# A change to a kernel

A Trainium2 kernel in raw Bass. Each change is traced through the code before it is run; then its result is given, and at the end why.

## The inputs

From the reference program:

~~~python
D_MODEL = 1024
BATCH = 1
SEQ = 256
DEPTH = 1
HEAD_DIM = 64
N_DIFF_HEADS = D_MODEL // 2 // (2 * HEAD_DIM)
DIFF_WIDTH = N_DIFF_HEADS * 2 * HEAD_DIM
N_DIL_HEADS = D_MODEL // 2 // HEAD_DIM
DIL_WIDTH = N_DIL_HEADS * HEAD_DIM
MIX_WIDTH = DIFF_WIDTH + DIL_WIDTH
DIL_PATTERNS = ((128, 1), (512, 4), (2048, 16))
N_BUCKETS = 32
REL_MAX_DIST = 1024
Q_BLOCK = 128
N_EXPERTS = 16
EC_K = 2
D_FF = 256 * ((8 * D_MODEL // 3 + 255) // 256)
NORM_EPS = 1e-6
SUBLN_EPS = 1e-5
NEG = -1e30
DEPTH_2 = 2
GRID_W = 64
CTX_LEN = 256
N_MIXERS = 3
ROPE_THETA = 10000.0
LN_EPS = 1e-5
RMS_EPS = 1e-6
D_FF_2 = 4 * D_MODEL
MLA_HEADS = 8
MLA_Q_RANK = 512
MLA_KV_RANK = 256
MLA_NOPE = 128
MLA_ROPE = 64
MLA_V = 128
NA_HEADS = 16
NA_HEAD_DIM = D_MODEL // NA_HEADS
NA_WIN_ROWS = 8
NA_WIN_COLS = 16
GQA_HEAD_DIM = 128
GQA_Q_HEADS = D_MODEL // GQA_HEAD_DIM
GQA_KV_HEADS = GQA_Q_HEADS // 4
GQA_GROUP = GQA_Q_HEADS // GQA_KV_HEADS
_drawn_inputs = setup_inputs
def setup_inputs(seed=0):
    out = dict(first_inputs(seed))
    for name, value in second_inputs(seed + 1).items():
        if name != "x":
            out[name + "_2"] = value
    return out
def setup_inputs(seed=0):
    import zlib
    import numpy as np
    out = dict(_drawn_inputs(seed))
    spreads = {}
    factors = {'lam_q1': 3.134,
     'lam_q2': 8.0,
     'subln_g': 4.225,
     'norm2_g': 3.586,
     'norm_f_g': 2.85,
     'mla_q_norm_2': 8.0,
     'mla_kv_norm_2': 8.0,
     'na_b_qkv_2': 8.0,
     'na_rpb_2': 8.0}
    for name, (base, spread) in spreads.items():
        noise = np.random.default_rng([zlib.crc32(name.encode()), seed]).standard_normal(out[name].shape)
        drawn = base * np.exp(spread * noise) if base else spread * noise
        out[name] = __import__('jax').numpy.asarray(drawn.astype(out[name].dtype))
    for name, factor in factors.items():
        out[name] = (out[name] * factor).astype(out[name].dtype)
    return out
~~~

## The kernel

This version passes the check below. Parts that the changes do not touch are left out, as marked.

~~~python
from contextlib import ExitStack
import numpy as np
import concourse.bass as bass
from concourse import mybir
F32 = mybir.dt.float32
ALU = mybir.AluOpType
ACT = mybir.ActivationFunctionType
AX = mybir.AxisListType
P = 128
D = 1024
KC = D // P
S = 256
# ... lines 13 to 18 left out
CAP = 2 * S // N_EXPERTS
D_FF = 2816
# ... lines 21 to 35 left out
C_ID, C_FLIP, C_MASK, C_ROPE, C_IOTA, C_ALL = 0, 128, 256, 512, 768, 800
# ... lines 37 to 80 left out
def build(nc, A):
    ctx = ExitStack()
    with nc.Block(no_gpsimd_drain=True) as block, ctx:
# ... lines 84 to 87 left out
        ps = ctx.enter_context(nc.psum_tensor("ps", [P, 8, 512], F32))
# ... lines 89 to 99 left out
        e_own = sem("moe_own")
        scp = sb("scp", [KC, 32])
        ident = cst[:, C_ID:C_ID + P]
# ... lines 103 to 245 left out
        class Pass(Run):
# ... lines 247 to 249 left out
            def part(self, i):
# ... lines 251 to 273 left out
            def ev(self, eng, on):
                for i, j in enumerate(self.jobs):
                    if j.on == on:
                        eng.wait_ge(job_done.sem, self.base + (i // self.per + 1) * self.per)
                        j.evac(self.part(i)).then_inc((job_act if on == "act" else job_dve).sem, 1)
# ... lines 279 to 310 left out
        class TurnedProducts:
# ... lines 312 to 378 left out
            def combine(self, dve, g):
# ... lines 380 to 382 left out
                def two(y):
# ... lines 384 to 404 left out
        def to_act(out, scale=1.0, bias=0.0, cols=None):
            return lambda bank: nc.scalar.activation(out, bank if cols is None else bank[:, 0:cols],
                                                     ACT.Identity, bias=bias, scale=scale)
        def to_dve(out, scale=None, bias=None, cols=None):
            def go(bank):
                b = bank if cols is None else bank[:, 0:cols]
                if scale is None and bias is None:
                    return nc.vector.tensor_copy(out, b)
                if bias is None:
                    return nc.vector.tensor_scalar(out, b, scale, None, ALU.mult)
                if scale is None:
                    return nc.vector.tensor_scalar(out, b, bias, None, ALU.add)
                return nc.vector.tensor_scalar(out, b, scale, bias, ALU.mult, ALU.add)
            return go
        def turn(i, out, scale=None, bias=None, cols=None):
            if i % 2 == 0:
                return to_act(out, 1.0 if scale is None else scale, 0.0 if bias is None else bias, cols), "act"
            return to_dve(out, scale, bias, cols), "dve"
        def transposes(n, src, dst, scale=None, bias=None):
            jobs = []
            for c in range(n):
                mms = [((P, t * P, t * P + P), src(t, c), ident, True, True, True, None) for t in range(NT)]
                ev, on = turn(c, dst(c), scale and scale(c), bias and bias(c), S)
# ... lines 428 to 431 left out
        class Attention:
# ... lines 433 to 445 left out
            def pe_units(self, pe):
                def scores(u):
                    if u >= 2:
                        pe.wait_ge(exp_done.sem, self.b["e"] + u - 1)
                    for lo, hi, lhsT, rhs, start, stop in self.units[u]["scores"]:
                        last = nc.tensor.matmul(ps[:, self.bank + u % 2, lo:hi], lhsT, rhs, start=start, stop=stop,
                                                skip_group_check=True)
                    last.then_inc(score_done.sem, 1)
                def turn_over(u):
# ... lines 455 to 458 left out
                    for t in range(nt):
                        for c in range(nk):
                            col = (c * nt + t) * P
                            last = nc.tensor.transpose(ps[:, self.bank + 2, col:col + P],
                                                       self.probs[:, u % 2, (t * nk + c) * P:(t * nk + c + 1) * P], ident)
# ... lines 464 to 491 left out
            def act_units(self, act):
                for u, unit in enumerate(self.units):
# ... lines 494 to 508 left out
            def dve_units(self, dve, own, tally):
# ... lines 510 to 517 left out
                def results(u):
# ... lines 519 to 521 left out
                    for t in range(unit["nt"]):
                        out = unit["out"](t)
                        o = 256 * (u % 2) + t * P
                        part = ps[:, self.bank + 3, o:o + out.shape[1]]
                        if unit.get("minus") is not None:
                            dve.wait_ge(out_done.sem, self.b["o"] + u)
                            last = nc.vector.scalar_tensor_tensor(out, part, inv[:, t:t + 1], out, ALU.mult, ALU.add)
                        else:
                            last = nc.vector.tensor_scalar(out, part, inv[:, t:t + 1], None, ALU.mult)
                    last.then_inc(out_done.sem, 1)
                top(0)
                for u, unit in enumerate(self.units):
# ... lines 534 to 556 left out
        class PairAttention:
# ... lines 558 to 572 left out
            def pe(self, pe, free):
                last_u = len(self.units) - 1
                def scores(u):
                    if u >= 2:
                        pe.wait_ge(self.top, 2 * (u - 1))
                    for b, lo, hi, lhsT, rhs, start, stop in self.units[u]["scores"]:
                        last = nc.tensor.matmul(ps[:, 2 * (u % 2) + b, lo:hi], lhsT, rhs, start=start, stop=stop,
                                                skip_group_check=True)
                    last.then_inc(self.scored, 1)
                def turn_over(u):
                    for b in range(2):
# ... lines 584 to 587 left out
                        for c in range(4):
                            last = nc.tensor.transpose(ps[:, 4 + i % self.TURNS, c * P:c * P + P],
                                                       self.probs[:, u % self.PROBS, b, c * P:c * P + P], ident)
                        last.then_inc(self.turned, 1)
                def times_values(j):
# ... lines 593 to 595 left out
                    for out, lhsT, rhs, start, stop in self.pairs[j]["values"](ps[:, 7, 256 * (j % 2):256 * (j % 2) + S],
                                                                               self.probsT[j % 2]):
                        last = nc.tensor.matmul(out, lhsT, rhs, start=start, stop=stop, skip_group_check=True)
# ... lines 599 to 611 left out
            def copy(self, act, u, b):
                i = 2 * u + b
                act.wait_ge(self.turned, i + 1)
                j, t = divmod(u, self.per)
# ... lines 616 to 619 left out
                return nc.scalar.activation(dst, src, ACT.Identity)
            def act(self, act):
                for u in range(len(self.units) + 1):
                    if u < len(self.units):
                        for b in range(2):
# ... lines 625 to 628 left out
                            nc.scalar.activation(probs, probs, ACT.Exp, bias=self.column(0, u, b), scale=-1.0,
# ... lines 630 to 655 left out
        class HeadPairs:
# ... lines 657 to 670 left out
            def pe(self, pe):
                n = len(self.units)
                def scores(u):
                    if u >= 2:
                        pe.wait_ge(self.exped, 2 * (u - 1))
                    for b, lo, hi, lhsT, rhs, start, stop in self.units[u]:
                        last = nc.tensor.matmul(ps[:, 2 * (u % 2) + b, lo:hi], lhsT, rhs, start=start, stop=stop,
                                                skip_group_check=True)
                    last.then_inc(self.scored, 1)
                def turn_over(u):
                    for b in range(2):
# ... lines 682 to 685 left out
                        for c in range(4):
                            last = nc.tensor.transpose(ps[:, 4 + i % self.TURNS, c * P:c * P + P],
                                                       self.probs[:, u % self.PROBS, b, c * P:c * P + P], ident)
                        last.then_inc(self.turned, 1)
                def times_values(j):
# ... lines 691 to 693 left out
                    for b in range(2):
                        for c in range(4):
                            last = nc.tensor.matmul(ps[:, 6 + j % 2, S * b:S * b + S], self.values(2 * j + b, c),
                                                    self.probsT[j % 2][:, b, c, :], start=(c == 0), stop=(c == 3),
                                                    skip_group_check=True)
# ... lines 699 to 708 left out
            def act(self, act):
                for u in range(len(self.units) + 1):
# ... lines 711 to 720 left out
                    if u >= 1:
                        j, t = divmod(u - 1, NT)
                        for b in range(2):
# ... lines 724 to 727 left out
                            nc.scalar.activation(self.probsT[j % 2][:, b, :, t * P:t * P + P],
                                                 ps[:, 4 + i % self.TURNS, :].rearrange("p (c q) -> p c q", c=4),
                                                 ACT.Identity).then_inc(self.copied, 1)
# ... lines 731 to 752 left out
        class FirstAttention:
# ... lines 754 to 767 left out
            def pe(self, pe):
                def scores(u):
# ... lines 770 to 772 left out
                    for t in range(NT):
                        for b in range(2):
                            rows = slice(HD * b, HD * b + HD)
                            last = nc.tensor.matmul(ps[:, b, t * S:t * S + S], qkT[rows, q, t * P:(t + 1) * P], qkT[rows, k, :],
                                                    start=True, stop=True, skip_group_check=True)
                    last.then_inc(self.scored, 1)
                def turn_over(u):
                    for b, i in enumerate(self.turns[u]):
# ... lines 781 to 783 left out
                        for c in range(2):
                            for t in range(NT):
                                at = t * S + c * P
                                last = nc.tensor.transpose(ps[:, 2 + i % 2, (c * NT + t) * P:(c * NT + t) * P + P],
                                                           self.probs[u % 3][:, b, at:at + P], ident)
                        last.then_inc(self.turned, 1)
                def times_values(u):
# ... lines 791 to 793 left out
                    for out, lhsT, rhs, start, stop in self.units[u]["values"](ps[:, 4 + u % 2, 0:S], self.probsT[u % 2]):
                        last = nc.tensor.matmul(out, lhsT, rhs, start=start, stop=stop, skip_group_check=True)
# ... lines 796 to 810 left out
            def act(self, act, between):
                n = len(self.units)
                for u in range(n + 1):
                    if u < n:
                        for b in range(2):
                            for t in range(NT):
# ... lines 817 to 820 left out
                                nc.scalar.activation(probs, probs, ACT.Exp, bias=self.columns(0, u, 2 * b + t, 1), scale=-1.0,
                                                     accum_out=self.columns(1, u, 2 * b + t, 1)).then_inc(self.exped, 1)
                    if u >= 1:
                        for b, i in enumerate(self.turns[u - 1]):
# ... lines 825 to 827 left out
                            nc.scalar.activation(self.probsT[(u - 1) % 2][:, b, :, :].rearrange("p c q -> p (c q)"),
                                                 ps[:, 2 + i % 2, :], ACT.Identity).then_inc(self.copied, 1)
                    between(act, u)
            def dve(self, dve):
                n = len(self.units)
                for u in range(n + 1):
# ... lines 834 to 852 left out
                    for b in range(2):
                        for t in range(NT):
                            part = self.probs[u % 3][:, b, t * S:t * S + S]
                            inv = self.columns(2, u, 2 * b + t, 1)
                            if b and unit["lam"] is not None:
                                whole = self.probs[u % 3][:, 0, t * S:t * S + S]
                                dve.wait_ge(self.scaled, 4 * u + t + 1)
                                last = nc.vector.scalar_tensor_tensor(whole, part, inv, whole, ALU.mult, ALU.add)
                            else:
                                last = nc.vector.tensor_scalar(part, part, inv, None, ALU.mult)
# ... lines 863 to 877 left out
        def rms_act(act, acts, dves, srcs, junk, at):
            for i, src in enumerate(srcs):
# ... lines 880 to 947 left out
        def plan_ada(layer, lo, hi):
            for i in range(lo, hi):
                half, k = divmod(i, KC)
# ... lines 951 to 963 left out
        def ada_jobs(layer, half, rows):
            jobs = []
            for b in range(2):
                chunk = 24 * half + 12 * b
                mms = [((P, P * c, P * c + P), rows[:, b, P * c:P * c + P], ident, True, True, True, None) for c in range(3)]
# ... lines 969 to 993 left out
        for lo, hi in ((3, 6), (6, 8), (0, 3)):
# ... lines 995 to 1033 left out
        cjobs = [Job([((P, 0, P), vrow[:, 0, :], ident, True, True, True, None)], to_dve(vcol[:, 0:P], cols=P), "dve"),
                 Job([((P, 0, V_ALL - P), vrow[0:V_ALL - P, 1, :], ident[0:V_ALL - P, 0:V_ALL - P], True, True, True, None)],
# ... lines 1036 to 1041 left out
        run_h = Run(transposes(KC, lambda t, c: h[:, t, c * P:(c + 1) * P], lambda c: hT[:, c, :],
                               scale=lambda c: vc(V_N1 + c)))
# ... lines 1044 to 1053 left out
        def value_jobs():
            jobs = []
            for n, lo in enumerate((1024, 2560)):
# ... lines 1057 to 1090 left out
        def _(sp):
# ... lines 1092 to 1099 left out
            src = bass.AP(tensor=table_dram.tensor, offset=table_dram.offset, ap=[[0, P], [1, 12 * 512]])
            sp.dma_start(table_rows, src).then_inc(t1, 16)
            sp.wait_ge(t1, 32)
            src = bass.AP(tensor=table_rows.tensor, offset=table_rows.offset + P - 1, ap=[[12 * 512 - 1, P], [512, 12], [1, WIN]])
# ... lines 1104 to 1106 left out
        def _(act):
# ... lines 1108 to 1130 left out
            nc.scalar.activation(h[:, 1, :], x[:, 1, :], ACT.Identity, scale=small[:, 1:2]).then_inc(a1.sem, a1("h1"))
            run_h.ev(act, "act")
            load_rows(rows[5:], later_loaded)
            for i, name in enumerate(("lam_q1", "lam_k1", "lam_q2", "lam_k2")):
# ... lines 1135 to 1137 left out
            nc.scalar.activation(small[:, 44:60], vcol[:, V_C:V_C + 16], ACT.Exp, scale=-1.0)\
# ... lines 1139 to 1201 left out
        def row_out(row, bank, eng):
            src = ps[:, bank, 0:ADA_W]
            return nc.scalar.activation(row, src, ACT.Identity) if eng == "act" else nc.vector.tensor_copy(row, src)
# ... lines 1205 to 1221 left out
        @block.sync
        def _(sp):
            feed(sp)
        @block.scalar
        def _(act):
            att1.act(act, between)
        @block.vector
        def _(dve):
            dve.wait_ge(win_loaded, 16)
            att1.dve(dve)
        early.close()
        gate_d = A["w_gate"].rearrange("l e k f -> (l e k) f")
        up_d = A["w_up"].rearrange("l e k f -> (l e k) f")
        down_d = A["w_down"].rearrange("l e k f -> (l e k) f")
# ... lines 1236 to 1243 stand in the diff
            return rows[:, c:c + n, :], n * D
        def mla_sources():
            dq = A["mla_w_dq_2"].rearrange("l (k p) f -> p (l k) f", p=P)
            uq = A["mla_w_uq_2"].rearrange("l (k p) f -> p (l k) f", p=P)
            return {"dq": [(dq[:, 4 * i:4 * i + 4, :], 4 * Q_RANK) for i in range(2)],
                    "dkv": [(A["mla_w_dkv_2"].rearrange("l (k p) f -> p (l k) f", p=P), KC * (KV_RANK + ROPE))],
                    "uq": [(uq[:, 2 * i:2 * i + 2, :], 2 * MLA_HEADS * (NOPE + ROPE)) for i in range(2)],
                    "ukv": [(A["mla_w_ukv_2"][0, k * P:(k + 1) * P, :], 2 * D) for k in range(2)]}
        def plan_mla(ids, *names):
            for name in names:
                if name == "o":
                    ids["o"] = plan_square(A["mla_w_o_2"].rearrange("l (k p) f -> p (l k) f", p=P))
                elif name in ("o0", "o1", "o2"):
                    lo = 3 * int(name[1])
# ... lines 1258 to 1264 left out
        def ctx_mlp_piece(w, m, q):
            if w == 1:
                rows = A["mlp_w1_2"][0, 2 * P * q:2 * P * (q + 1), bass.ds(m * D, D)]
                return rows.rearrange("(k p) f -> p k f", p=P), 2 * D
            return mlp_piece(0, 2, m * 4 + q)
        def mlp_piece(layer, w, g):
            if w == 1:
                return A["mlp_w1_2"][layer].rearrange("(k p) f -> p k f", p=P)[:, :, bass.ds(g * (2 * P), 2 * P)], KC * 2 * P
            return A["mlp_w2_2"][layer, bass.ds(g * (2 * P), 2 * P), :].rearrange("(k p) f -> p k f", p=P), 2 * D
# ... lines 1274 to 1281 left out
        def plan_expert(e):
            for i in range(PIECES):
# ... lines 1284 to 1296 left out
        for d in range(2):
            for i in range(PIECES):
# ... lines 1299 to 1332 left out
        def load_gate(eng, n, gate):
            eng.wait_ge(gate_stored, 32 if n < 2 else 64)
            eng.dma_start(gate[:, :], gate_rows[n:n + 1, :].partition_broadcast(P).rearrange("q o d -> q (o d)"))\
# ... lines 1336 to 1338 left out
        xe = sb("xe", [KC, CAP], keep)
# ... lines 1340 to 1351 left out
        ahead = sb("first_expert", [EARLY, D_FF], mid)
# ... lines 1353 to 1357 left out
        xe_ready, e_add = sem("xe_ready"), sem("moe_added")
        run_ada = Run(ada_jobs(0, 0, rows0[:, 0:2, :]) + ada_jobs(0, 1, rows0[:, 2:4, :]), (0, 1, 6, 7))
        run_m = Run(transposes(DIFF_HEADS, lambda t, c: mix[:, t, c * P:(c + 1) * P], lambda c: hT[:, c, :],
                               scale=lambda c: scol[:, c:c + 1]), (0, 1))
        def out_jobs():
            jobs = []
            for t in range(NT):
                for half in range(2):
                    mms = [((P, 0, 512), hT[:, k, t * P:(t + 1) * P], sq_at(id_out, k, 512 * half, 512 * half + 512),
                            k == 4, k == 3, False, id_out[k][0]) for k in (4, 5, 6, 7, 0, 1, 2, 3)]
                    part = x[:, t, 512 * half:512 * half + 512]
                    jobs.append(Job(mms, lambda bank, part=part: nc.vector.tensor_tensor(part, bank, part, ALU.add),
                                    "dve", [id_out[k][0] for k in (0, 3, 6)] if (t, half) == (1, 1) else ()))
            return jobs
        def turned_jobs():
            jobs = []
            for t in range(NT):
                for b in range(2):
                    mms = [((P, c * P, c * P + P), h[:, t, (4 * b + c) * P:(4 * b + c + 1) * P], ident, True, True, True, None)
                           for c in range(4)]
                    dst = hT[:, 4 * b:4 * b + 4, t * P:(t + 1) * P]
                    def ev(bank, b=b, dst=dst):
                        src = bank.rearrange("p (c s) -> p c s", c=4)
                        return nc.vector.tensor_copy(dst, src) if b else nc.scalar.activation(dst, src, ACT.Identity)
# ... lines 1382 to 1394 left out
        run_at = Run([Job([((16, t * P, t * P + P), aff[:, t, :], ident, True, True, True, None) for t in range(NT)],
                          lambda bank: nc.vector.tensor_copy(affT[0:16, :], bank[0:16, 0:S]), "dve")], (6,))
        run_st = Run([Job([((P, t * 16, t * 16 + 16), affT[0:16, t * P:(t + 1) * P], ident[0:16, 0:16], True, True, True, None)
# ... lines 1398 to 1403 left out
        def gathered(bank):
            gain = vcol[:, V_N2:V_N2 + KC].rearrange("p (c o) -> p c o", o=1).to_broadcast([P, KC, CAP])
            return nc.vector.tensor_tensor(xe[:, :, :], bank[:, 0:KC * CAP].rearrange("p (c s) -> p c s", c=KC), gain, ALU.mult)
        def first_gathered(bank):
            gain = vcol[:, V_N2:V_N2 + KC].rearrange("p (q b o) -> p q b o", b=2, o=1).to_broadcast([P, 4, 2, CAP])
            return nc.vector.tensor_tensor(xe[:, :, :].rearrange("p (q b) s -> p q b s", b=2),
# ... lines 1410 to 1414 left out
        run_g = Run([Job([((P, b * P, b * P + P), picked[:, b * P:b * P + P], ident, True, True, True, None) for b in range(2)],
# ... lines 1416 to 1467 left out
        def _(act):
# ... lines 1469 to 1503 left out
            nc.scalar.activation(picked[:, :], ps[:, 4, 0:2 * P], ACT.Identity).then_inc(a2.sem, a2("picked"))
            run_g.ev(act, "act")
        @block.vector
        def _(dve):
# ... lines 1508 to 1525 left out
            for i in (1, 4):
                part = modc[:, 0, 8 * i:8 * i + 8, :]
                link(dve, nc.vector.tensor_scalar(part, part, 1.0, None, ALU.add))
# ... lines 1529 to 1578 left out
            nc.vector.memset(small[:, 61:62], 0.0).then_inc(e_add, 2)
# ... lines 1580 to 1582 left out
        def one_plus(dve, i):
            part = modc[:, 1, 8 * i:8 * i + 8, :]
            link(dve, nc.vector.tensor_scalar(part, part, 1.0, None, ALU.add))
        ln_loaded = Count(sem("ln_loaded"))
        streams = (x, cx)
        def modulated(layer, which, s, dst, off=0):
            y = streams[s]
            return transposes(KC, lambda t, c: y[:, t, c * P:(c + 1) * P], lambda c: dst[:, c, off:off + S],
                              scale=lambda c: mod(layer, which + 1, c, s), bias=lambda c: mod(layer, which, c, s))
        def gate_jobs(layer, which, s, gB, on=None):
            jobs = []
            for half in range(2):
                mms = [((P, c * P, c * P + P), mod(layer, which, 4 * half + c, s).to_broadcast([P, P]), ident,
# ... lines 1596 to 1599 left out
        def row_jobs(col, dst):
            jobs = []
            for half in range(2):
                mms = [((P, c * P, c * P + P), vc(col + 4 * half + c).to_broadcast([P, P]), ident, True, True, False, None)
# ... lines 1604 to 1607 left out
        def load_ln(act, which, layer, lnb):
            for i, g in enumerate("gb"):
# ... lines 1610 to 1612 left out
        def gated(bank, part, gate):
            link(nc.vector, nc.vector.tensor_tensor(bank, bank, gate, ALU.mult))
            return nc.vector.scalar_tensor_tensor(part, part, ALPHA, bank, ALU.mult, ALU.add)
        def square_jobs(oT, where, s, gB):
            jobs = []
            for t in range(NT):
                for half in range(2):
                    mms = [((P, 0, 512), oT[:, k, t * P:(t + 1) * P], sq_at(where, k, 512 * half, 512 * half + 512),
                            k == 0, k == KC - 1, False, where[k][0]) for k in range(KC)]
                    part = streams[s][:, t, 512 * half:512 * half + 512]
                    gate = gB[:, 512 * half:512 * half + 512]
                    jobs.append(Job(mms, lambda bank, part=part, gate=gate: gated(bank, part, gate), "dve",
                                    sorted({n for n, _ in where.values()}) if (t, half) == (1, 1) else ()))
            return jobs
        class LatentAttention:
            def __init__(self, s, ids, buf, banks):
# ... lines 1629 to 1649 left out
                queries_turned = transposes(4, lambda t, c: cq[:, t, c * P:(c + 1) * P], lambda c: cqT[:, c, :],
                                            scale=lambda c: vc(V_QN + c))
                latents_turned = transposes(2, lambda t, c: ckv[:, t, c * P:(c + 1) * P], lambda c: ckvT[:, c, :],
                                            scale=lambda c: vc(V_KVN + c)) \
# ... lines 1654 to 1658 left out
                def spread(i, out, scale=None, cols=None):
                    if s:
                        return turn(i, out, scale, None, cols)
                    return to_act(out, 1.0 if scale is None else scale, 0.0, cols), "act"
# ... lines 1663 to 1702 left out
                if s == 0:
                    units = []
                    for j in range(MLA_HEADS // 2):
                        for t in range(NT):
                            sc = []
                            for b in range(2):
                                for n, keys in enumerate((kTc, kT)):
                                    sc.append((b, n * S, n * S + S, qT[:, 2 * j + b, t * P:(t + 1) * P], keys[:, 2 * j + b, :],
                                               n == 0, False))
                            for n, rot in enumerate((kpeTc, kpeT)):
# ... lines 1713 to 1736 left out
            def rope(self, dve, y, groups, table, t, scratch):
# ... lines 1738 to 1745 left out
                for i, (z, n) in enumerate(((x1, 0), (x2, 1), (x1, 1), (x2, 0))):
# ... lines 1747 to 1819 left out
            def tokens_dve(self, dve):
                cq, ckv, kpe, a, v = self.buf["cq"], self.buf["ckv"], self.buf["kpe"], self.a, self.v
                def invert(i, width, squares, var, root):
                    dve.wait_ge(a.sem, a.at(squares))
                    part = small[:, i:i + 2]
                    nc.vector.tensor_scalar(part, part, 1.0 / width, 1e-6, ALU.mult, ALU.add).then_inc(v.sem, v(var))
                    dve.wait_ge(a.sem, a.at(root))
                    link(dve, nc.vector.reciprocal(part, part))
# ... lines 1828 to 1878 left out
        eg = hg = hgT = ye
# ... lines 1880 to 1918 left out
        for t in range(NT):
            for half in range(2):
                mms = [((P, 0, 512), buf["hT"][:, k, t * P:(t + 1) * P], ctx_w("nv", k, 512 * half, 512), k == 0, k == KC - 1,
                        False, ids_c[f"nv{k // 2}"]) for k in range(KC)]
                def ev(bank, t=t, half=half):
                    part = slice(512 * half, 512 * half + 512)
                    return nc.vector.tensor_tensor(cx[:, t, part], bank, vbc[:, part], ALU.add)
                jobs.append(Job(mms, ev, "dve"))
        run_nv = Pass(jobs, CB, 1, nv_used)
        ca = Steps(sem("ctx_act"), ["ln_sd", "ln_sd2"])
        cv = Steps(sem("ctx_dve"), ["ln_var", "ln_done", "ln_var2", "ln_done2"])
        moe_used = sem("moe_piece_used")
        UNITS = [(2, i) for i in (3, 6, 9, 12, 15)] + [(3, i) for i in (2, 5, 8)]
        gs_ready = sem("gs_ready")
        own_ready, weighed_ready, gathered_out = \
            sem("own_ready"), sem("weighed_ready"), sem("moe_gathered")
        e_tr2 = sem("moe_tr2")
        e_exp, e_h, e_tr, e_trA, e_trV = (sem(f"moe_{n}") for n in ("exp", "h", "tr", "trA", "trV"))
# ... lines 1937 to 1969 stand in the diff
                elif i == 2 * KC + 5:
                    pe.wait_ge(e_trV, e + 1)
                c0 = 3 * (i - 2 * KC)
                for half in range(2):
                    for c in range(c0, min(c0 + 3, FCH)):
                        j = c % 4
                        if c < 16:
                            at = P * (c % 4) + 32 * (c // 4)
                        else:
                            at = P * (4 + c % 2) + 32 * ((c - 16) // 2)
                        last = nc.tensor.matmul(ps[32 * j:32 * j + 32, GATE if half else UP, :], hgT[:, at:at + 32],
                                                w[:, (c - c0) * D + 512 * half:(c - c0) * D + 512 * half + 512],
                                                start=(c < 4), stop=(c >= FCH - 4))
                last.then_inc(moe_used, 1)
# ... lines 1984 to 1989 stand in the diff
                    for t in range(NT):
                        last = nc.tensor.transpose(ps[:, 3, S + t * P:S + t * P + P],
                                                   weighed[:, t, :, :].rearrange("p j s -> p (j s)"), ident)
                    last.then_inc(gathered_out, 1)
            pe.wait_ge(gs_ready, e + 1)
            pe.wait_ge(xe_ready, e + 2)
            pe.wait_ge(e_yA, e + 1)
            pe.wait_ge(e_yV, e + 1)
            for t in range(NT):
                for half in range(2):
                    last = nc.tensor.matmul(ps[:, 2 * t + half, :], gs[:, t * P:(t + 1) * P],
# ... lines 2001 to 2023 stand in the diff
            gathered(ps[:, 3, :]).then_inc(xe_ready, 1)
            nc.vector.tensor_copy(gs[:, :], ps[:, 3, S:2 * S]).then_inc(gs_ready, 1)
            if beside:
                beside(dve)
            dve.wait_ge(moe_used, e * PIECES + PIECES)
            nc.vector.tensor_copy(ye[:, 512:1024], ps[:, GATE, :]).then_inc(e_yV, 1)
            for t in range(NT):
                dve.wait_ge(e_sc, e * 2 + (t + 2))
                nc.vector.tensor_tensor(x[:, t, :], ps[:, 2 * t:2 * t + 2, :].rearrange("p b f -> p (b f)"),
                                        x[:, t, :], ALU.add).then_inc(e_add, 1)
        @block.tensor
        def _(pe):
            def attention_front(pe):
                lat.run_q.finished(pe)
# ... lines 2038 to 2096 left out
            def straight(e):
# ... lines 2098 to 2103 left out
                def used(i):
                    if (e, i) in moe_ids:
                        released[moe_ids[e, i]] = (moe_used, e * PIECES + i + 1)
# ... lines 2107 to 2109 left out
            with pe.Fori(0, PAIRS) as m:
                for d in range(2):
                    def piece(i):
                        return slot(pairs.arrived(pe, m, pair_at[d, i]), SLOT)
                    def used(i):
                        pairs.uses(pair_at[d, i], moe_used, (LEAD + d) * PIECES + i + 1, 2 * PIECES)
                    def mlp_part(i):
# ... lines 2117 to 2121 left out
                        if d == 0:
                            if q == 0:
                                pe.wait_ge(c_added, m + 1)
                            for k in range(2):
                                for fc in range(KC):
                                    last = nc.tensor.matmul(ps[:, CB[fc // 2], S * (fc % 2):S * (fc % 2) + S],
                                                            w[:, k, fc * P:(fc + 1) * P], buf["hT"][:, 2 * q + k, :],
                                                            start=(q == 0 and k == 0 and fc % 2 == 0),
                                                            stop=(q == 3 and k == 1), skip_group_check=True)
                        else:
                            if q == 0:
                                pe.wait_ge(c_square, m * 4 + 4)
                            for t in range(NT):
                                for half in range(2):
                                    for fc in range(2):
                                        last = nc.tensor.matmul(ps[:, CB[2 * t + half], :],
# ... lines 2138 to 2140 left out
                                                                skip_group_check=True)
# ... lines 2142 to 2153 left out
        def _(pool):
# ... lines 2155 to 2157 left out
            with pool.Fori(0, N_EXPERTS) as e:
                pool.wait_ge(gathered_out, e + 1)
                nc.gpsimd.tensor_copy(chosen[:, :, :], sel[:, :, bass.ds(e + 1, 1), :].rearrange("p t o s -> p t (o s)"))
                nc.gpsimd.tensor_copy(own[:, :, 0:CAP], sel[:, :, bass.ds(e, 1), :].rearrange("p t o s -> p t (o s)"))
                nc.gpsimd.tensor_copy(own[:, :, CAP:CAP + 1], aff[:, :, bass.ds(e, 1)]).then_inc(own_ready, 1)
                pool.wait_ge(own_ready, e + 1)
                for t in range(NT):
                    mine = own[:, t, 0:CAP].rearrange("p (o s) -> p o s", o=1).to_broadcast([P, 4, CAP])
                    gate = own[:, t, CAP:CAP + 1].rearrange("p (o s) -> p o s", o=1).to_broadcast([P, 4, CAP])
                    last = nc.gpsimd.tensor_tensor(weighed[:, t, :, :], mine, gate, ALU.mult)
                last.then_inc(weighed_ready, 1)
        @block.scalar
        def _(act):
            nc.scalar.activation(small[:, 63:64], zeros[:, 0:1], ACT.Identity).then_inc(e_sc, 1)
# ... lines 2172 to 2279 left out
        def _(act):
            nc.scalar.activation(small[:, 60:61], zeros[:, 0:1], ACT.Sqrt)
            act.wait_ge(e_add, 2 * N_EXPERTS + 1)
            nc.scalar.activation(gB[:, :], x[:, 0, :], ACT.Square, accum_out=inv_f[:, 0:1]).then_inc(af.sem, af("sq0"))
            act.wait_ge(e_add, 2 * N_EXPERTS + 2)
# ... lines 2285 to 2292 left out
        def _(dve):
            link(dve, nc.vector.tensor_tensor(fold[:, 0, :], vcol[:, V_NF:V_NF + 8],
                                              modc[:, 0, 8:16, 0:1].rearrange("p c o -> p (c o)"), ALU.mult))
            dve.wait_ge(e_add, 2 * N_EXPERTS + 2)
# ... lines 2297 to 2302 left out
            for t in range(NT):
                last = nc.vector.tensor_scalar(diag[:, t, :], ident, inv_f[:, t:t + 1], None, ALU.mult)
# ... lines 2305 to 2354 left out
        def mlp(name, layer, s, ids, banks_free, input_normed, prefetch=None, beside=None, tail=None, finish=None, mixed=None):
# ... lines 2356 to 2412 left out
            def _(pe):
# ... lines 2414 to 2420 left out
                def first(g):
# ... lines 2422 to 2430 left out
                    for n in (0, 1, 6, 4, 3, 5, 2) if g == 0 else range(7):
# ... lines 2432 to 2449 left out
                        for k in range(4):
                            last = nc.tensor.matmul(ps[:, bank + b, at * P:at * P + P], lhs[:, k, :], rhs[:, k, :],
                                                    start=(k == 0), stop=(k == 3), skip_group_check=True)
                    last.then_inc(first_done.sem, 1)
                    released[ids[1, g]] = (first_done.sem, fb + g + 1)
                def product(n, g):
# ... lines 2456 to 2460 left out
                    return nc.tensor.matmul(ps[:, BANK[n], :], lhs, rhs, start=(g == 0), stop=(g == FAST - 1),
                                            skip_group_check=True)
                def plain(g, t, half):
                    w2 = slot(ids[2, g], 2 * D).rearrange("p (k f) -> p k f", k=2)
                    for fc in range(2):
                        last = nc.tensor.matmul(ps[:, LATE_BANK[t, half], :], h1(g)[:, fc, t * P:(t + 1) * P],
                                                w2[:, fc, 512 * half:512 * half + 512], start=(g == FAST and fc == 0),
                                                stop=(g == GROUPS - 1 and fc == 1), skip_group_check=True)
# ... lines 2469 to 2511 left out
            def _(act):
# ... lines 2513 to 2520 left out
                nc.scalar.activation(tokens[:, 0, :, :].rearrange("p k f -> p (k f)"), ps[:, BANK[1], :], ACT.Identity)\
# ... lines 2522 to 2525 left out
            def _(dve):
# ... lines 2527 to 2555 left out
                def combine(g):
                    bank = 2 * (g % 4)
                    b0, b1 = ps[:, bank, :], ps[:, bank + 1, :]
                    def two(y):
# ... lines 2560 to 2564 left out
                    link(dve, nc.vector.tensor_tensor(parts[:, 0:7:6, :], two(b0[:, P:3 * P]), both(parts[:, 7, :]), ALU.add))
                    link(dve, nc.vector.tensor_tensor(parts[:, 5, :], parts[:, 6, :], b0[:, 3 * P:4 * P], ALU.add))
                    link(dve, nc.vector.tensor_tensor(parts[:, 3:5, :], parts[:, 5:7, :], both(b1[:, 0:P]), ALU.add))
                    nc.vector.tensor_tensor(parts[:, 1:3, :], parts[:, 4:6, :], two(b1[:, P:3 * P]), ALU.add)\
# ... lines 2569 to 2573 left out
                def join():
                    def flat(i):
                        return tokens[:, i, :, :].rearrange("p k f -> p (k f)")
                    C = view(hT, 4, 512)
                    one, u2, u3 = flat(0), flat(1), flat(2)
                    dve.wait_ge(first_product_out.sem, yb + 1)
                    for i, (out, left, n, op) in enumerate(((C[:, 0, :], one, 2, ALU.add), (u2, one, 6, ALU.add),
# ... lines 2581 to 2586 left out
                    for t in range(NT):
                        for half in range(2):
                            part, gate = C[:, 2 * t + half, :], gB[:, 512 * half:512 * half + 512]
                            y = x[:, t, 512 * half:512 * half + 512]
                            link(dve, nc.vector.tensor_tensor(part, part, gate, ALU.mult))
                            last = nc.vector.scalar_tensor_tensor(y, y, ALPHA, part, ALU.mult, ALU.add)
# ... lines 2593 to 2642 left out
        for i, (k, n) in enumerate((("cq", NT), ("cqT", 4), ("qpe", NT))):
# ... lines 2644 to 2654 left out
        def _(sp):
            feed(sp)
            rpb = A["na_rpb_2"]
            src = bass.AP(tensor=rpb.tensor, offset=rpb.offset, ap=[[0, GRID_W], [1, NA_HEADS * RPB_N]])
# ... lines 2659 to 2695 left out
        def load_window(act):
            act.wait_ge(rpb_stored, 16)
            for half in range(2):
                src = bass.AP(tensor=rpb_rows.tensor, offset=rpb_rows.offset + 4 * RPB_W + 15 + RPB_W * (1 - half),
# ... lines 2700 to 2704 left out
        class BiasTables:
            def __init__(self):
                self.cleared, self.ready = sem("na_zeros"), sem("na_tables")
            def pool(self, pool):
# ... lines 2709 to 2714 left out
                for head in range(NA_HEADS):
# ... lines 2716 to 2718 left out
                    win = bass.AP(tensor=win.tensor, offset=win.offset, ap=[list(win.ap[0]), [RPB_W, 6], [1, GRID_W]])
# ... lines 2720 to 2743 left out
        def qk_out(g, f, part):
            n = 2 * (g % 4) + f
            if g < 4:
                dst = qT[:, n, :].rearrange("p (i s) -> p i s", i=2)
                return nc.scalar.activation(dst, part, ACT.Identity, bias=bq[:, n:n + 1], scale=HD ** -0.5)
            dst = kT[:, n, S:2 * S].rearrange("p (i s) -> p i s", i=2)
            return nc.scalar.activation(dst, part, ACT.Identity, bias=vc(V_BQKV + KC + n), scale=1.0)
# ... lines 2751 to 2804 left out
        for j in range(KC):
            for t in range(NT):
                def table(b, j=j, t=t):
                    zero = ring[:, j, 2 * D:2 * D + S]
                    step = S + TABLE * b + 2 * GRID_W * (1 - t)
                    return bass.AP(tensor=zero.tensor, offset=zero.offset, ap=[list(zero.ap[0]), [step, 2], [1, S]])
# ... lines 2811 to 2895 left out
~~~

## The check

Each version is built for the chip and then run in the instruction-level simulator with its race detector on. The run must end, and the outputs must be finite and agree with the reference within bounds. A version can fail by a data race, a semaphore race, a deadlock, NaN or inf, wrong values, a read of memory that it has not written, or a refusal by the build. The simulator fills memory that was never written with NaN and refuses most reads of bytes that still belong to an earlier tile.

## Change 1, to the kernel above

~~~diff
--- before.py
+++ after.py
@@ -1236,8 +1236,8 @@
         PIECES = 24
         def moe_piece(e, i):
             if i < 2 * KC:
-                src = (gate_d, up_d)[i % 2]
-                return src[bass.ds(e * D + (i // 2) * P, P), :], D_FF
+                src = (gate_d, up_d)[i // KC]
+                return src[bass.ds(e * D + (i % KC) * P, P), :], D_FF
             c = 3 * (i - 2 * KC)
             n = min(3, FCH - c)
             rows = down_d[bass.ds(e * D_FF, D_FF), :].rearrange("(p c) f -> p c f", p=P)
@@ -1937,33 +1937,32 @@
         e_yA, e_yV, e_sc = sem("moe_yA"), sem("moe_yV"), sem("moe_scattered")
         c_used, c_relu, c_square, c_added = \
             sem("ctx_mlp_used"), sem("ctx_relu"), sem("ctx_square"), sem("ctx_mlp_added")
-        GATE, REST, UP = 0, 1, 2
+        GATE, REST, UP, UP_SIDE = 0, 1, 2, 3
         def expert_pe(pe, e, piece, used, between):
             pe.wait_ge(xe_ready, e + 1)
             for i in range(2 * KC):
-                k, up = divmod(i, 2)
-                if i < 2:
-                    pe.wait_ge(e_add, e * 2 + (i + 1))
+                up, k = divmod(i, KC)
+                if k == 0:
+                    pe.wait_ge(e_add, e * 2 + (up + 1))
                 w = piece(i)[:, 0:D_FF].rearrange("p (f c) -> p f c", c=FCH)
                 for j in range(4):
                     nc.tensor.matmul(ps[32 * j:32 * j + 32, UP if up else GATE, :], xe[:, k, :], w[:, :, 4 * j:4 * j + 4],
                                      start=(k == 0), stop=(k == KC - 1))
                 for j in range(4):
                     two = w[:, :, 16 + 2 * min(j, 2):18 + 2 * min(j, 2)]
-                    last = nc.tensor.matmul(ps[32 * j:32 * j + 32, REST, 256 * up:256 * up + 256], xe[:, k, :], two,
-                                            start=(k == 0 and not up), stop=(k == KC - 1), skip_group_check=True)
+                    last = nc.tensor.matmul(ps[32 * j:32 * j + 32, UP_SIDE if up else REST, 0:256], xe[:, k, :], two,
+                                            start=(k == 0), stop=(k == KC - 1))
                 last.then_inc(moe_used, 1)
                 used(i)
                 between(i)
             pe.wait_ge(e_h, e * 2 + 1)
             for i in range(4):
-                last = nc.tensor.transpose(ps[:, 3, P * i:P * i + P], hg[:, i:512:4], ident)
+                last = nc.tensor.transpose(ps[:, REST, P * i:P * i + P], hg[:, i:512:4], ident)
             last.then_inc(e_tr, 1)
             pe.wait_ge(e_trA, e + 1)
             for i in range(2 * KC, PIECES):
                 w = piece(i)
                 if i == 2 * KC + 3:
-                    pe.wait_ge(e_h, e * 2 + 2)
                     for n in range(2):
                         last = nc.tensor.transpose(ps[:, REST, P * n:P * n + P], hg[:, 512 + n:768:2], ident)
                     last.then_inc(e_tr2, 1)
@@ -1984,6 +1983,7 @@
                 used(i)
                 between(i)
                 if i == 2 * KC + 1:
+                    pe.wait_ge(e_h, e * 2 + 2)
                     pe.wait_ge(weighed_ready, e + 1)
                     for (_, lo, hi), lhsT, rhs, start, stop, _, _ in gather_mms(lambda t: chosen[:, t, :], 0):
                         nc.tensor.matmul(ps[:, 3, lo:hi], lhsT, rhs, start=start, stop=stop)
@@ -2001,23 +2001,23 @@
                                             ye[:, 512 * half:512 * half + 512], start=True, stop=True)
                 last.then_inc(e_sc, 1)
         def expert_act(act, e, beside=None):
-            act.wait_ge(moe_used, e * PIECES + 2 * KC)
+            act.wait_ge(moe_used, e * PIECES + KC)
             nc.scalar.activation(eg[:, 0:512], ps[:, 0, :], ACT.Tanh, scale=0.5).then_inc(e_exp, 1)
             nc.scalar.activation(eg[:, 512:768], ps[:, REST, 0:256], ACT.Tanh, scale=0.5).then_inc(e_exp, 1)
             act.wait_ge(e_tr, e + 1)
-            nc.scalar.activation(hgT[:, 0:512], ps[:, 3, :], ACT.Identity, scale=0.5).then_inc(e_trA, 1)
+            nc.scalar.activation(hgT[:, 0:512], ps[:, REST, :], ACT.Identity, scale=0.5).then_inc(e_trA, 1)
             if beside:
                 beside(act)
             act.wait_ge(moe_used, e * PIECES + PIECES)
             nc.scalar.activation(ye[:, 0:512], ps[:, UP, :], ACT.Identity).then_inc(e_yA, 1)
         def expert_dve(dve, e, beside=None):
-            for n, (lo, hi, gate, up) in enumerate(((0, 512, ps[:, GATE, :], ps[:, UP, :]),
-                                                    (512, 768, ps[:, REST, 0:256], ps[:, REST, 256:512]))):
-                part = eg[:, lo:hi]
+            for n, (lo, hi, gate) in enumerate(((0, 512, ps[:, GATE, :]), (512, 768, ps[:, REST, 0:256]))):
                 dve.wait_ge(e_exp, e * 2 + (n + 1))
-                nc.vector.scalar_tensor_tensor(part, part, 1.0, gate, ALU.add, ALU.mult).then_inc(e_own, 1)
+                nc.vector.scalar_tensor_tensor(eg[:, lo:hi], eg[:, lo:hi], 1.0, gate, ALU.add, ALU.mult).then_inc(e_own, 1)
+            dve.wait_ge(moe_used, e * PIECES + 2 * KC)
+            for n, (lo, hi, up) in enumerate(((0, 512, ps[:, UP, :]), (512, 768, ps[:, UP_SIDE, 0:256]))):
                 dve.wait_ge(e_own, e * 2 + (n + 1))
-                nc.vector.tensor_tensor(part, up, part, ALU.mult).then_inc(e_h, 1)
+                nc.vector.tensor_tensor(eg[:, lo:hi], up, eg[:, lo:hi], ALU.mult).then_inc(e_h, 1)
             dve.wait_ge(e_tr2, e + 1)
             nc.vector.tensor_scalar(hgT[:, 512:768], ps[:, REST, 0:256], 0.5, None, ALU.mult).then_inc(e_trV, 1)
             dve.wait_ge(gathered_out, e + 2)
~~~

### Trace

1. Hunks in order.
- `moe_piece`: pieces 0..7 become gate rows and 8..15 up rows. Each is still 128 rows by D_FF=2816; the down pieces are untouched.
- `UP_SIDE = 3` is added. In `expert_pe`, `up, k = divmod(i, KC)`, the `e_add` waits move to i=0 and i=8, and the side columns go to bank 1 (gate) or bank 3 (up), columns 0:256.
- The first four transposes go to bank 1 instead of 3.
- The wait `e_h >= 2e+2` moves from i=19 to i=17, before the bank 3 gather.
- `expert_act` starts at `moe_used >= 24e+8` and reads the turned half from bank 1.
- `expert_dve` issues both gate products, waits for `moe_used >= 24e+16`, then issues both up products.

2. Data mapping. The old i=0,1,2 were gate k0, up k0, gate k1. The new i=0, 7, 8, 15 are gate k0, gate k7, up k0, up k7. `divmod(i, 8)` gives (0,0), (0,7), (1,0), (1,7), matching `(gate_d, up_d)[i // KC]` and row offset `(i % KC)*P`. `xe[:, k, :]` uses the same k. Whether `ahead` (`[EARLY, D_FF]`) fills part of a first-expert piece by a hard-coded source is in left-out lines. Piece 0 is gate k0 in both versions.

3. Shapes. D_FF=22*128, so `w` is [128,128,22]. Four chunks give 512 columns and a pair gives 256, one 2 KiB bank at most. Side chunks start at 16, 18, 20, 20, inside 22. Outputs begin at partitions 0, 32, 64, 96.

4. Accumulation flags. Could `start=(k == 0)` on the up side clear gate sums? The Trainium skill's PSUM page says a first matmul clears bits for its bank and the quadrants it writes. Up side is bank 3, gate side is bank 1, and the four j write different quadrants. Each quadrant gets one start (k=0) and one stop (k=7). Dropping `skip_group_check` leaves the same form that the GATE matmuls already use without it. No sum is lost.

5. Start of expert e, banks against the x additions. The memset gives `e_add` 2, and each expert adds 2. For e=5, 12 stands after expert 4. The addition at t=0 reads banks 0,1 and brings 11; t=1 reads banks 2,3 and brings 12. Gate pieces write banks 0,1 after `e_add >= 11`. Up pieces write 2,3 after `>= 12`. For e=0 both are met by the memset, and e=15 needs 31 and 32, reached by expert 14.

6. Bank 3 is now written at i=8 instead of after `e_h`. Is the previous gather still being read? Its readers are `gathered(ps[:, 3, :])` and the `gs` copy, counted by `xe_ready` and `gs_ready`. PE waits for both before its scatter matmuls, and then `e_add` covers the scatter result in bank 3. For the first expert PE waits for `xe_ready >= 1`, but other early readers of bank 3 stand in left-out lines.

7. ACT starts earlier. At `24e+8` all gate matmuls are complete, because matmuls complete in program order. PE goes on writing banks 2,3 while ACT reads 0 and then 1. No bank is shared. DVE's first gate product reads bank 0 after `e_exp >= 2e+1`, possibly beside ACT on bank 1. Its second reads bank 1 only after `e_exp >= 2e+2`.

8. The line `eg = hg = hgT = ye` makes all four names one buffer. Does the earlier Tanh overwrite `ye` of expert e-1? The scatter matmuls that read it precede expert e's pieces on PE, so `moe_used >= 24e+8` covers them. PE had also waited for `e_yA` and `e_yV`, covering the writes by ACT and DVE. The WAR hazard is closed.

9. DVE dependencies. The first product writes `eg[:, 0:512]` and brings `e_own` to 2e+1, the second `eg[:, 512:768]` to 2e+2. The up products wait for exactly those values, so each same-engine read-after-write has its semaphore. Both increments come from one engine in its order; a later one cannot meet the 2e+1 wait in place of the first. `moe_used >= 24e+16` orders the reads of banks 2 and 3. Each instruction has one PSUM tensor and one SBUF tensor, which is legal.

10. Transposes to bank 1 after only `e_h >= 2e+1`: may the second gate product still read bank 1? It is issued before the up product that increments `e_h`. The Trainium skill's PSUM page calls the VectorE queue strict FIFO, and its VectorE page warns that this does not make same-engine data visible and that an instruction not held may start early. Here no result is consumed; only the older instruction's read of 256 columns must be over before a younger 512-column instruction completes. The kernel also signals a group of DVE operations by the last one, as in `results` and the `diag` loop. ACT's second Tanh is covered through `e_exp` to that second product. The race suspicion closes, with this order as the thinnest link.

11. Next, the other down-side banks. Down matmuls from i=16 start with `start=(c < 4)` in banks 2 and 0. Bank 2's reader is the first up product (`e_h` 2e+1), and bank 0's readers come before it. Meanwhile the second up product may read bank 3. PE next writes bank 3 at i=17, after `e_h >= 2e+2`.

12. Bank 1 again: ACT's copy to `hgT[:, 0:512]` raises `e_trA`, which PE waits for before i=16, and the i=19 transposes follow. Their source `hg[:, 512:768]` is complete by the `e_h >= 2e+2` wait at i=17. `hgT[:, 0:512]` overwrites `hg` only after `e_tr`, and the DVE product running beside it writes 512:768, which is disjoint. DVE overwrites 512:768 after `e_tr2`; PE first uses it at i=21 (c=16,17), behind `e_trV`.

13. Deadlock? PE at i=17 needs `e_h` 2e+2, which needs `e_exp`, `e_own` and `moe_used` 24e+16, all reachable before PE stops. DVE formerly waited indirectly for 24e+16 through `e_exp`, so nothing ahead of `beside` waits for a later event. PE's pieces before 16 never wait for ACT or DVE of the same expert. The symbolic wait has the same form as existing ones in the loop. Counts per expert stay 2, 2, 2 for `e_exp`, `e_own`, `e_h` and 24 for `moe_used`.

14. Bank 3's gather begins after the up-side group has stopped and been read. The gather flags are unchanged, and a start clears the bits left by the up sums. `xe` is rewritten only after `gathered_out >= e+2`, raised after i=17, when all sixteen `xe` readers are over.

15. Forecast: no certain fault appears. The riskiest access is the gather write to bank 3 against DVE's read of `UP_SIDE`, closed by the moved `pe.wait_ge(e_h, e * 2 + 2)`. Next is the bank 1 transpose, which rests on DVE queue order. The version should pass, with a small allowance for unseen early-load lines.

Verdict before the run: it passes the check (chance of passing: 88 in 100).

### Result

The version passed the check. It also gave the right result on a Trainium2 chip.

## Why change 1 passed

A near version failed with a data race:

~~~text
PsumBankConflict: PSUM bank conflict (core 0): PE WRITE(ps) and the earlier Activation READ(ps) both use PSUM bank 1, partitions 0-31, and nothing orders them: the earlier instruction is Activation instruction #116 and engine PE is only synchronized with Activation instructions through #112.
Prior Instruction I-5679 : ACT Activation out=[dt.float32@expert_work_set+512:[[1024, 128], [1, 256]]] in=[dt.float32@ps_set+512:[[4096, 128], [1, 256]], 0, 0.5, 0] func=ActivationFunctionType.Tanh  update:S[moe_exp]++1
[cut]
~~~

From that version to this one (the hunks that bear on the fault; one other is left out):

~~~diff
--- before.py
+++ after.py
@@ -1938,5 +1938,5 @@
         c_used, c_relu, c_square, c_added = \
             sem("ctx_mlp_used"), sem("ctx_relu"), sem("ctx_square"), sem("ctx_mlp_added")
-        GATE, REST, UP = 0, 1, 2
+        GATE, REST, UP, UP_SIDE = 0, 1, 2, 3
         def expert_pe(pe, e, piece, used, between):
             pe.wait_ge(xe_ready, e + 1)
@@ -1951,6 +1951,6 @@
                 for j in range(4):
                     two = w[:, :, 16 + 2 * min(j, 2):18 + 2 * min(j, 2)]
-                    last = nc.tensor.matmul(ps[32 * j:32 * j + 32, REST, 256 * up:256 * up + 256], xe[:, k, :], two,
-                                            start=(k == 0 and not up), stop=(k == KC - 1), skip_group_check=True)
+                    last = nc.tensor.matmul(ps[32 * j:32 * j + 32, UP_SIDE if up else REST, 0:256], xe[:, k, :], two,
+                                            start=(k == 0), stop=(k == KC - 1))
                 last.then_inc(moe_used, 1)
                 used(i)
@@ -1958,5 +1958,5 @@
             pe.wait_ge(e_h, e * 2 + 1)
             for i in range(4):
-                last = nc.tensor.transpose(ps[:, 3, P * i:P * i + P], hg[:, i:512:4], ident)
+                last = nc.tensor.transpose(ps[:, REST, P * i:P * i + P], hg[:, i:512:4], ident)
             last.then_inc(e_tr, 1)
             pe.wait_ge(e_trA, e + 1)
@@ -1964,5 +1964,4 @@
                 w = piece(i)
                 if i == 2 * KC + 3:
-                    pe.wait_ge(e_h, e * 2 + 2)
                     for n in range(2):
                         last = nc.tensor.transpose(ps[:, REST, P * n:P * n + P], hg[:, 512 + n:768:2], ident)
@@ -1985,4 +1984,5 @@
                 between(i)
                 if i == 2 * KC + 1:
+                    pe.wait_ge(e_h, e * 2 + 2)
                     pe.wait_ge(weighed_ready, e + 1)
                     for (_, lo, hi), lhsT, rhs, start, stop, _, _ in gather_mms(lambda t: chosen[:, t, :], 0):
@@ -2016,5 +2016,5 @@
                 nc.vector.scalar_tensor_tensor(eg[:, lo:hi], eg[:, lo:hi], 1.0, gate, ALU.add, ALU.mult).then_inc(e_own, 1)
             dve.wait_ge(moe_used, e * PIECES + 2 * KC)
-            for n, (lo, hi, up) in enumerate(((0, 512, ps[:, UP, :]), (512, 768, ps[:, REST, 256:512]))):
+            for n, (lo, hi, up) in enumerate(((0, 512, ps[:, UP, :]), (512, 768, ps[:, UP_SIDE, 0:256]))):
                 dve.wait_ge(e_own, e * 2 + (n + 1))
                 nc.vector.tensor_tensor(eg[:, lo:hi], up, eg[:, lo:hi], ALU.mult).then_inc(e_h, 1)
~~~

The weak place is the early start of ScalarE. It now waits only for `moe_used` at `e * PIECES + KC`, so its Tanh of `ps[:, REST, 0:256]` runs while PE is on the up pieces, and no wait holds PE back from that read.

The code closes this by bank: the up side sums go to `UP_SIDE if up else REST, 0:256`, bank 3, so PE writes banks 2 and 3 while banks 0 and 1 are read. The near version wrote them to `ps[..., REST, 256 * up:256 * up + 256]`. Its message names a PE write against exactly the Tanh read at `ps_set+512`, bank 1, with PE synchronized only through #112 and the read at #116. The PE instruction is not named; likely it is an up side matmul on partitions 0-31. Disjoint columns did not help, because the message and the Trainium skill's PSUM page both judge by bank and 32-partition quadrant.

Bank 3 then needs care of its own. The four transposes moved to `REST`, since the wait `e_h, e * 2 + 1` leaves the second up product still reading bank 3. The `e_h, e * 2 + 2` wait moved ahead of the gather, which is PE's next write there. In the passing kernel before the change, ScalarE waited for all `2 * KC` pieces, which protected the shared bank.

The trace in hindsight. The forecast was right. Step 7 decided it: PE on banks 2 and 3, ScalarE on 0 and 1, "No bank is shared", the very clash the near run reports. Steps 10, 11 and 14 close the reuse of banks 1 and 3. Step 15 ranks the gather first, though step 7 held the riskier access.

Step 13 overreaches with "PE's pieces before 16 never wait for ACT or DVE of the same expert": `between(i)` also runs for those pieces and the printed body waits on `c_added` and `c_square`; at which pieces is left out, so the claim is unproved. Steps 2 and 6 left `ahead` and the early bank 3 readers to unseen lines. The simulator pass settles these and step 10's queue order for the checker; the chip run shows a right result.

To carry over. When an engine's wait is lowered so that it reads PSUM beside running matmuls, list the banks those later matmuls write and, where they share a 32-partition quadrant with the read and nothing orders them after it, require them to differ from the banks being read, since disjoint columns of one bank do not count; then recheck every reuse of the bank that took over.
